# A change to a kernel

A Trainium2 kernel in raw Bass. Each change is traced through the code before it is run; then its result is given, and at the end why.

## The inputs

From the reference program:

~~~python
D_MODEL = 1024
BATCH = 1
SEQ = 256
DEPTH = 2
GRID_W = 64
CTX_LEN = 256
N_EVEN = (DEPTH + 1) // 2
N_ODD = DEPTH // 2
C_HYENA = D_MODEL // 2
C_NA = D_MODEL - C_HYENA
NA_HEAD_DIM = 32
NA_HEADS = C_NA // NA_HEAD_DIM
NA_WIN_R = 8
NA_WIN_C = 16
NA_QB = 16
NA_BAND = NA_QB + NA_WIN_C
HYENA_ORDER = 2
HYENA_SHORT = 3
HYENA_EMB = 33
HYENA_BANDS = (HYENA_EMB - 1) // 2
HYENA_FILTER_HID = 64
HYENA_FAST_DECAY = 0.3
HYENA_SLOW_DECAY = 1.5
HYENA_TARGET = 1e-2
F_GROUPS = 4
D_FF = 2816
N_EXPERTS = 8
TOP_K = 2
D_FF_EXPERT = 3584
N_MOD = 6
EPS = 1e-6
NEG_INF = -1e30
N_MIXERS = 2
N_RET = (DEPTH + 1) // 2
N_S5 = DEPTH // 2
RET_HEADS = 4
RET_DK = D_MODEL // RET_HEADS
RET_DV = 2 * RET_DK
RET_QK = RET_HEADS * RET_DK
RET_V = RET_HEADS * RET_DV
RET_PROJ = 2 * RET_QK + 2 * RET_V
RET_CHUNK = 128
ROPE_BASE = 10000.0
S5_GROUP = 16
S5_GROUPS = D_MODEL // S5_GROUP
S5_STATE = 64
DT_MIN = 1e-3
DT_MAX = 1e-1
CONV_W = 3
_drawn_inputs = setup_inputs
def setup_inputs(seed=0):
    out = dict(first_inputs(seed))
    for name, value in second_inputs(seed + 1).items():
        if name != "x":
            out[name + "_2"] = value
    return out
def setup_inputs(seed=0):
    import zlib
    import numpy as np
    out = dict(_drawn_inputs(seed))
    spreads = {}
    factors = {'hy_f_b1': 2.96,
     'hy_f_b2': 3.605,
     'na_rpb': 4.767,
     's5_lam_re_2': 64.0,
     's5_log_dt_2': 120.672,
     's5_b_re_2': 192.016,
     's5_b_im_2': 23.382,
     's5_c_re_2': 172.856,
     's5_c_im_2': 25.269,
     'ffn_conv_b_2': 5.171,
     'final_norm_g_2': 22.693,
     'hy_f_freq': 3.258,
     's5_lam_im_2': 5.511,
     'hy_short_b': 2.702,
     'b_router': 2.708}
    for name, (base, spread) in spreads.items():
        noise = np.random.default_rng([zlib.crc32(name.encode()), seed]).standard_normal(out[name].shape)
        drawn = base * np.exp(spread * noise) if base else spread * noise
        out[name] = __import__('jax').numpy.asarray(drawn.astype(out[name].dtype))
    for name, factor in factors.items():
        out[name] = (out[name] * factor).astype(out[name].dtype)
    return out
~~~

## The kernel

This version passes the check below. Parts that the changes do not touch are left out, as marked.

~~~python
import math
from contextlib import ExitStack
import numpy as np
import concourse.bass as bass
from concourse import mybir
F32 = mybir.dt.float32
F32R = mybir.dt.float32r
I32 = mybir.dt.int32
U32 = mybir.dt.uint32
ACT = mybir.ActivationFunctionType
ALU = mybir.AluOpType
AX = mybir.AxisListType
P = 128
D = 1024
KD = D // P
SEQ = 256
# ... lines 17 to 19 left out
BANK = 512
# ... lines 21 to 26 left out
GRID_W = 64
GRID_R = SEQ // GRID_W
WIN_R, WIN_C = 8, 16
RPB_R, RPB_C = 2 * WIN_R - 1, 2 * WIN_C - 1
# ... lines 31 to 35 left out
FFE = 3584
# ... lines 37 to 42 left out
RING = 7
TILE = 2048
# ... lines 45 to 53 left out
    def step(self, ins, sem=None):
        sem = sem or self.own
# ... lines 56 to 58 left out
    def link(self, ins, sem=None):
# ... lines 60 to 67 left out
class Stream:
    def __init__(self, items, landed, done, earlier, done_earlier):
        self.items, self.landed, self.done = items, landed, done
        self.earlier, self.done_earlier = earlier, done_earlier
        self.first = {}
        for i, it in enumerate(items):
            self.first.setdefault(it[0], i)
    def need(self, pe, i):
        pe.wait_ge(self.landed[i % RING], 16 * (self.earlier[i % RING] + i // RING + 1))
    def wait_done(self, eng, i):
        eng.wait_ge(self.done, self.done_earlier + i + 1)
ADA_GROUPS = N_MOD * D // TILE
# ... lines 80 to 85 left out
def row_tiles(name, w):
    rows = TILE * P // w.shape[1]
    return [(name, w[rows * j:rows * (j + 1), :], rows // P) for j in range(w.shape[0] // rows)]
MOE_CHUNKS = FFE // BANK
MOE_STEPS = MOE_CHUNKS + 2
def moe_order():
    order = []
# ... lines 93 to 97 left out
NARROW_BLOCKS = [(0, 1)] + [(c, 2) for c in range(1, MOE_CHUNKS, 2)]
BLOCK_STEPS = len(NARROW_BLOCKS) + 2
def pair_order():
    order = [("L", kind, 0, h) for kind in ("w1", "w3") for h in range(2)]
    order += [("H", kind, 0, h) for kind in ("w1", "w3") for h in range(2)]
    for c in range(1, MOE_STEPS):
        for kind, chunk in (("w1", c), ("w2", c - 2), ("w3", c)):
            if 0 <= chunk < MOE_CHUNKS:
                order += [(who, kind, chunk, h) for who in "HL" for h in range(2)]
    return order
def block_tiles(s):
    return 2 * NARROW_BLOCKS[s][1]
def block_upto(s):
    return sum(n for _, n in NARROW_BLOCKS[:s + 1])
def block_order():
    order = []
    for s in range(BLOCK_STEPS):
        for name, block in (("w1", s), ("w2", s - 2), ("w3", s)):
# ... lines 116 to 121 stand in the diff
            return ctx.enter_context(nc.sbuf_tensor(name, shape, dt))
        sems = {}
        def sem(name):
            if name not in sems:
                sems[name] = ctx.enter_context(nc.semaphore(name))
            return sems[name]
# ... lines 128 to 143 left out
        landed = [sem(f"landed{i}") for i in range(RING)]
        sa = Stream(items, landed, sem("tiles_done"), [0] * RING, 0)
        moe_first = len(items)
# ... lines 147 to 149 left out
        def conv_ffn_tiles(layer):
            tiles = []
# ... lines 152 to 168 left out
        X = sb("X", [P, TT, D])
        h_at = nc.sbuf_base
        H = sb("H", [P, TT, D])
        HT = sb("HT", [P, KD, SEQ])
# ... lines 173 to 179 left out
        ident = sb("ident", [P, P])
# ... lines 181 to 187 left out
        PS = [ctx.enter_context(nc.psum_tensor(f"bank{i}", [P, BANK], F32)) for i in range(8)]
        def at(off, *shape, parts=P):
            n = int(np.prod(shape))
            assert off + n <= ARENA
            v = arena[0:parts, off:off + n]
            names = "abcd"[:len(shape)]
            if len(shape) > 1:
                v = v.rearrange(f"p ({' '.join(names)}) -> p {' '.join(names)}",
                                **{k: s for k, s in zip(names[1:], shape[1:])})
            return v
        def slot(i):
            return ring[:, i % RING, :]
        def cols_of(i, k):
            return slot(i).rearrange("p (k n) -> p k n", k=k)
        def bank(i, a=None):
            return PS[i][:, :] if a is None else PS[i][:, :].rearrange("p (a b) -> p a b", a=a)
# ... lines 204 to 228 left out
        QT = at(3072, 4, SEQ)
# ... lines 230 to 241 left out
        HCT = at(8192, KD, SEQ)
# ... lines 243 to 271 left out
        SIL = [at(5632 + 512 * i, 2, SEQ) for i in range(2)]
# ... lines 273 to 296 left out
        def parts(name, at_byte, off, *shape):
            return nc.alloc_sbuf_tensor_at(name, [P, *shape], F32R, offset=at_byte + 4 * off)
        E8 = EXPERTS
        NARROW, WIDE, EXTRA = 64, P, 32
        MIDDLE = NARROW + EXTRA
# ... lines 302 to 304 left out
        NEXT = 2 * COLS
        CAND = 2 * E8
        SPLIT = 4
        HALF = TILE // 2
        WH = [parts(f"w_high{i}", arena_at, HALF * i, HALF) for i in range(SPLIT)]
        WL = [parts(f"w_low{i}", arena_at, HALF * (SPLIT + i), HALF) for i in range(SPLIT)]
# ... lines 311 to 317 stand in the diff
        XGX = at(11520, KD, EXTRA)
        XGH = parts("tokens_high", ad_at, 0, KD, P)
        XGL = parts("tokens_low", ad_at, D, KD, P)
        PMH, PMLX = at(11776, TT, P), at(20480, TT, NARROW + EXTRA)
        PML, PMX = PMLX[:, :, 0:NARROW], PMLX[:, :, NARROW:NARROW + EXTRA]
        PGW, PGN, PGX = (at(12096 + 256 * i, TT, P) for i in range(3))
        PGT = at(12864, 2, SEQ)
        PGTX = at(13376, SEQ)
        YE, YEX, YEN = at(13632, D), at(14656, SEQ), at(16768, BANK)
        GTN, GTX = at(14912, BANK), at(15424, SEQ)
        WR = at(15680, KD, EXPERTS)
        BR8 = at(15744, EXPERTS)
        IOTA, IOTAN, IOTAX, BEFORE = (at(15752 + P * i, P) for i in range(4))
        LOGITS = at(16384, SEQ, parts=E8)
        CUR = at(17280, 4, TT)
# ... lines 333 to 339 stand in the diff
        PW = at(16268, 6, TT)
        hidden = HT[:, :, :].rearrange("p a b -> p (a b)")
        MS = [hidden[:, BANK * i:BANK * (i + 1)] for i in range(2)]
        MSX = [hidden[:, D + P * i:D + P * (i + 1)] for i in range(2)]
        MSN = [hidden[:, D + SEQ * (i + 1):D + SEQ * (i + 2)] for i in range(2)]
# ... lines 345 to 351 stand in the diff
            return v if len(shape) == 1 else v.rearrange("p (a b) -> p a b", b=shape[1])
        LG, M8, IDXF, MASK = (in_ad(TT * E8 * i, TT, E8) for i in range(4))
        IDX = in_ad(TT * E8 * 4, TT, E8).bitcast(U32)
        OH = [in_ad(TT * E8 * (5 + i), TT, E8) for i in range(2)]
        SLOT, GATE, GT1 = (in_ad(TT * E8 * (7 + i), TT, E8) for i in range(3))
# ... lines 357 to 381 left out
        HID_HIGH = parts("hid_high", arena_at, 0, FF_CHUNKS, SEQ)
# ... lines 383 to 394 left out
        def ret_halves(first, last):
            return [(2 * (i - 2) + h, i, h) for i in range(first, last) for h in range(2)]
# ... lines 397 to 400 left out
        NT = len(moe_tiles)
        HALVES = 2 * NT
        tile_at = {t: i for i, t in enumerate(moe_tiles)}
        block_list = block_order()
        block_at = {t: i for i, t in enumerate(block_list)}
# ... lines 406 to 412 stand in the diff
            return 2 * tile_at[kind, c, 0] + q
        def all_rounds(eng, narrow, mid, wide):
            eng.wait_ge(sem("route_ready"), 4)
            n_first, n_mid, n_wide = (eng.value_load(small_i[0:1, i:i + 1], min_val=1, max_val=most) for i, most in enumerate((7, 7, 5)))
            with eng.Fori(0, n_first) as g:
# ... lines 418 to 425 left out
        def tile_landed(eng, g, i):
            j = moe_first + i
            eng.wait_ge(sa.landed[j % RING], g * (16 * NT // RING) + 16 * (j // RING + 1))
        def tile_wait(eng, g, i):
            eng.wait_ge(sem("tile_used"), g * NT + (RING + i + 1))
        def used_wait(eng, j, half):
            eng.wait_ge(sem("w_used"), j * HALVES + (USED_FREE + half + 1))
        def block_load(sp, e, i):
            kind, s, h = block_list[i]
            c, n = NARROW_BLOCKS[s]
            j = moe_first + i
            if kind == "w2":
                src = A["moe_w2"][0].rearrange("e r n -> (e r) n")[bass.ds(e * FFE + (BANK * c + 256 * h), 256), :]
                ins = sp.dma_start(cols_of(j, 2), src.rearrange("(p k) n -> p k n", k=2))
            else:
                rows = BANK // n
# ... lines 442 to 455 stand in the diff
            ins.then_inc(sa.landed[j % RING], 16)
        def moe_sync(sp):
            def expert(g):
                return sp.value_load(EXPERT_AT[0:1, bass.ds(g, 1)], min_val=0, max_val=EXPERTS - 1)
            def narrow(g):
                e = expert(g)
                for i in range(NT):
                    tile_wait(sp, g, i - RING)
                    block_load(sp, e, i)
            def mid(p, r, g):
# ... lines 466 to 477 stand in the diff
            tile_wait(sp, rounds, last - 2 * NT)
        def moe_pool(pool, gain):
            gain("moe", A["norm_g"][1, 1])
            pool.wait_ge(sem("x_ready"), 3)
            pool.dma_start(WR, A["w_router"]).then_inc(sem("route_landed"), 16)
# ... lines 483 to 486 left out
        def moe_tensor(pe, mod_rows):
# ... lines 488 to 501 left out
            for k in range(KD):
                mod_rows(sa, 2, 1, k, k + 1, 5)
                if k >= KD - RING:
                    pe.matmul(PS[6][:, 1:2], ident[:, :], ones[:, 0:1], start=True, stop=True).then_inc(sem("tile_used"), 1)
            pe.matmul(PS[6][:, 0:1], ident[:, :], ones[:, 0:1], start=True, stop=True).then_inc(sem("w_used"), USED_FREE)
# ... lines 507 to 528 left out
            def narrow(g):
                def up(kind, s, b):
                    chunks = NARROW_BLOCKS[s][1]
                    ks, cols = 4 // chunks, SEQ * chunks
# ... lines 533 to 540 left out
                        mm.then_inc(sem("tile_used"), 1)
                pe.wait_ge(sem("light_x"), g + 1)
                pe.wait_ge(sem("xg_high"), g + 1)
                for s in range(BLOCK_STEPS):
                    if s < BLOCKS:
                        if s >= 2:
                            pe.wait_ge(sem("moe_silu"), g * MOE_CHUNKS + block_upto(s - 2))
# ... lines 548 to 552 left out
                    if 1 <= s <= BLOCKS:
                        if s == 1:
                            pe.wait_ge(sem("pgt_ready"), g + 1)
                        else:
                            pe.wait_ge(sem("hid_turned"), g * MOE_CHUNKS + block_upto(s - 2))
                        pe.wait_ge(sem("moe_hid"), g * MOE_CHUNKS + block_upto(s - 1))
                        chunks = NARROW_BLOCKS[s - 1][1]
# ... lines 560 to 562 left out
                        mm.then_inc(sem("moe_turned"), chunks)
                    if s == BLOCKS:
                        pe.wait_ge(sem("moe_silu"), g * MOE_CHUNKS + MOE_CHUNKS)
# ... lines 566 to 568 left out
                    if s >= 2:
                        pe.wait_ge(sem("hid_turned"), g * MOE_CHUNKS + block_upto(s - 2))
                        for h in range(block_tiles(s - 2)):
                            i = block_at["w2", s - 2, h]
                            tile_landed(pe, g, i)
                            w = cols_of(moe_first + i, 2)
                            group, b = divmod(2 * h, 2 * NARROW_BLOCKS[s - 2][1])
                            for k in range(2):
                                for n in range(2):
                                    mm = pe.matmul(PS[4][64 * n:64 * n + 64, :], MHTN[s % 2][:, b + k, 64 * group:64 * group + 64],
                                                   w[:, k, BANK * n:BANK * n + BANK],
                                                   start=s == 2 and h + k == 0, stop=i == NT - 1 and k == 1)
                            mm.then_inc(sem("tile_used"), 1)
                    if s < BLOCKS:
                        up("w3", s, 2 + s % 2)
                pe.wait_ge(sem("ye_ready"), g + 1)
                for t in range(TT):
                    for n in range(2):
# ... lines 587 to 605 stand in the diff
                    for n in range(4):
                        rows = slice(32 * n, 32 * n + 32)
                        if kind == "w2":
                            q = 2 * h + k
                            mm = pe.matmul(out[rows, :], hid[c % 2][:, 32 * q:32 * q + 32], w[:, k, SEQ * n:SEQ * n + SEQ],
                                           start=c + q == 0, stop=c == MOE_CHUNKS - 1 and q == 3)
                        else:
                            o = w1 if kind == "w1" else w3
                            mm = pe.matmul(o[rows, :], tokens[:, 4 * h + k, :], w[:, k, P * n:P * n + P],
                                           start=h + k == 0, stop=h == 1 and k == 3)
                return mm
            def gates_to_rows(r, heavy, light, extra):
# ... lines 618 to 621 left out
                turn_gates(XSUM, extra).then_inc(sem("gate_turned"), 1)
            def scatter_quarter(gates, y, odd, last):
                for t in range(TT):
                    for n in range(2):
                        x = 2 * n + (odd + t) % 2
                        o = SEQ * (x % 2)
                        mm = pe.matmul(PS[4 + 2 * t + n][:, o:o + SEQ], gates[32 * x:32 * x + 32, P * t:P * t + P], y[32 * x:32 * x + 32, :],
                                       start=False, stop=last)
                return mm
            def scatter_half(gates, y, first):
                for t in range(TT):
                    for n in range(2):
                        mm = pe.matmul(bank(4 + 2 * t + n), gates[64 * n:64 * n + 64, P * t:P * t + P], y[64 * n:64 * n + 64, :],
# ... lines 635 to 687 stand in the diff
                pe.wait_ge(sem("ye_ready"), r + 1)
                scatter_half(PGT[:, 0, :], YE[:, 0:BANK], True)
                scatter_half(PGT[:, 1, :], YEN, False).then_inc(sem("part_scattered"), 1)
                pe.wait_ge(sem("part_scattered"), p * 3 + 1)
                scatter_quarter(PGTX, YEX, 0, False).then_inc(sem("part_scattered"), 2)
                pe.wait_ge(sem("part_scattered"), p * 3 + 3)
                scatter_quarter(PGTX, YEX, 1, True).then_inc(sem("scattered"), 1)
            def wide(j, p, r, g):
                def main(kind, c, q):
# ... lines 697 to 699 left out
                    for m in range(2):
                        if kind == "w2":
                            high, low, k, b = MHTH[c % 2], MHTL[c % 2], q, 4 + m
                            first, last = c == 0 and q == 0, c == MOE_CHUNKS - 1 and q == 3
                        else:
                            high, low, k, b = XGH, XGL, 2 * q + m, 0 if kind == "w1" else 1
                            first, last = k == 0, k == KD - 1
                        cols = slice(BANK * m, BANK * m + BANK)
# ... lines 708 to 711 left out
                def extra(kind, c, h):
                    quarter_part(kind, c, h, pair_at["H", kind, c, h], XGX, MHTX, XW1, XW3, XSUM).then_inc(sem("tile_used"), 1)
                def light(kind, c, h):
                    i = pair_at["L", kind, c, h]
                    tile_landed(pe, g, i)
                    quarter_part(kind, c, h, i, XGF[:, :, 0:EXTRA], MHTL4, YW1, YW3, YSUM).then_inc(sem("tile_used"), 1)
                def turn_hidden(c):
                    pe.wait_ge(sem("moe_hid"), r * MOE_CHUNKS + (c + 1))
                    for q in range(4):
                        pe.transpose(PS[1][:, P * q:P * q + P], MS[c % 2][:, P * q:P * q + P], ident[:, :])
                    pe.transpose(XW3, MSX[c % 2], ident[:, :])
                    pe.transpose(YW3, MSN[c % 2][:, 0:P], ident[:, :]).then_inc(sem("moe_turned"), 1)
                def tiles(kind, c, turned=None):
                    for q in range(2):
                        main(kind, c, q)
                    if turned is not None:
                        turn_hidden(turned)
                    extra(kind, c, 0)
                    for q in range(2, 4):
                        main(kind, c, q)
                    extra(kind, c, 1)
                    for h in range(2):
                        light(kind, c, h)
# ... lines 735 to 737 left out
                        pe.wait_ge(sem("xg_high"), r + 1)
# ... lines 739 to 749 left out
                        pe.wait_ge(sem("moe_silu"), r * MOE_CHUNKS + c)
                        tiles("w1", c, c - 1)
# ... lines 752 to 755 left out
                        pe.wait_ge(sem("hid_turned"), r * MOE_CHUNKS + (c - 1))
                        tiles("w2", c - 2, MOE_CHUNKS - 1 if c == MOE_CHUNKS else None)
                    if c < MOE_CHUNKS:
                        pe.wait_ge(sem("hid_turned"), r * MOE_CHUNKS + c)
                        pe.wait_ge(sem("pair_low"), j * MOE_CHUNKS + c)
                        tiles("w3", c)
# ... lines 762 to 764 left out
                pe.wait_ge(sem("ye_ready"), r + 1)
# ... lines 766 to 778 left out
            pe.wait_ge(sem("xg_high"), turns + 1)
            pe.matmul(PS[2][:, 0:1], ident[:, :], ones[:, 0:1], start=True, stop=True).then_inc(sem("moe_done"), 1)
            pe.wait_ge(sem("moe_added"), 1)
        def moe_scalar(act, ch):
            act.wait_ge(sem("route_counted"), 1)
            ch.step(act.activation(LOGITS, PS[0][0:E8, 0:SEQ], ACT.Copy), sem("pair_exp"))
# ... lines 785 to 787 left out
            def tokens_first():
                act.wait_ge(sem("light_gathered"), 1)
                for i in range(2):
                    ins = act.activation(XGF[:, 4 * i:4 * i + 4, :], PS[2 + i][:, 0:SEQ].rearrange("p (k n) -> p k n", k=4), ACT.Copy)
                ins.then_inc(sem("light_x"), 1)
            def tokens_small(r):
                act.wait_ge(sem("light_gathered"), r + 1)
                for i in range(2):
                    small = PS[2 + i][:, 0:4 * (NARROW + EXTRA)].rearrange("p (k n) -> p k n", k=4)
                    act.activation(XGF[:, 4 * i:4 * i + 4, :], small[:, :, 0:NARROW], ACT.Copy)
                    ins = act.activation(XGX[:, 4 * i:4 * i + 4, :], small[:, :, NARROW:NARROW + EXTRA], ACT.Copy)
                ins.then_inc(sem("light_x"), 1)
            def tokens_heavy(r):
                act.wait_ge(sem("heavy_gathered"), r + 1)
                for i in range(2):
                    ins = act.activation(XGH[:, 4 * i:4 * i + 4, :], bank(i, 4), ACT.Copy)
                ins.then_inc(sem("xg_high"), 1)
            tokens_first()
            def narrow(g):
                for s in range(BLOCK_STEPS - 1):
                    if s < BLOCKS:
                        tile_wait(act, g, block_at["w1", s, block_tiles(s) - 1])
                        if s >= 2:
                            act.wait_ge(sem("moe_turned"), g * MOE_CHUNKS + block_upto(s - 2))
                        chunks = NARROW_BLOCKS[s][1]
                        m = slice(0, SEQ * chunks)
                        act.activation(MS[s % 2][:, m], PS[s % 2][:, m], ACT.Silu).then_inc(sem("moe_silu"), chunks)
                    if s >= 1:
                        act.wait_ge(sem("moe_turned"), g * MOE_CHUNKS + block_upto(s - 1))
                        if s >= 3:
                            tile_wait(act, g, block_at["w2", s - 3, block_tiles(s - 3) - 1])
                        chunks = NARROW_BLOCKS[s - 1][1]
                        m = slice(0, 2 * chunks)
                        act.activation(MHTN[(s - 1) % 2][:, m, :], bank(7, 4)[:, m, :], ACT.Copy).then_inc(sem("hid_turned"), chunks)
# ... lines 822 to 845 stand in the diff
                def split(kind, c, first=0, last=4):
                    for q in range(first, last):
                        half = half_of(kind, c, q)
                        i = pair_at["H", kind, c, q // 2]
                        if q % 2 == 0:
                            tile_landed(act, g, i)
                        used_wait(act, j, half - SPLIT)
                        act.activation(WH[half % SPLIT][:, :], slot(moe_first + i)[:, HALF * (q % 2):HALF * (q % 2) + HALF], ACT.Copy)\
                            .then_inc(sem("w_high"), 1)
                def silu(c):
                    used_wait(act, j, half_of("w1", c, 3))
                    if c >= 2:
                        act.wait_ge(sem("moe_turned"), r * MOE_CHUNKS + (c - 1))
                    act.activation(MS[c % 2], bank(0), ACT.Silu)
                    tile_wait(act, g, max(pair_at[who, "w1", c, 1] for who in "HL"))
                    act.activation(MSX[c % 2], XW1, ACT.Silu)
                    act.activation(MSN[c % 2][:, 0:P], YW1, ACT.Silu).then_inc(sem("moe_silu"), 1)
                def hidden_high(c):
                    act.wait_ge(sem("moe_turned"), r * MOE_CHUNKS + (c + 1))
                    act.activation(MHTX[c % 2], XW3, ACT.Copy)
                    act.activation(MHTH[c % 2][:, :, :], bank(1, 4), ACT.Copy).then_inc(sem("pair_high"), 1)
                    act.activation(MHTL4[c % 2], YW3, ACT.Copy).then_inc(sem("hid_turned"), 1)
# ... lines 868 to 887 left out
        def moe_vector(dve, ch, mod_ready):
# ... lines 889 to 924 left out
            last = slice(CAND - 1, CAND)
# ... lines 926 to 963 left out
            for t in range(TT):
                ins = dve.tensor_scalar(PML[:, t, :], IOTA[:, 0:NARROW], CUR[:, 0, t:t + 1], None, ALU.is_equal)
# ... lines 966 to 978 left out
            def pick(lk, light, heavy):
# ... lines 980 to 982 left out
                for t in range(TT):
# ... lines 984 to 993 left out
                    ins = dve.tensor_scalar(PMH[:, t, :], IOTA, where, None, ALU.is_equal)
                ins.then_inc(sem("pick_ready"), 1)
            def tokens_mid(r):
                dve.wait_ge(sem("xg_high"), r + 1)
# ... lines 998 to 1000 left out
                dve.wait_ge(sem("xg_high"), r + 1)
# ... lines 1002 to 1005 left out
            for t in range(TT):
                ins = dve.tensor_scalar(PGN[:, t, :], IOTAN, CUR[:, 0, t:t + 1], CUR[:, 1, t:t + 1], ALU.is_equal, ALU.mult)
            ins.then_inc(sem("pick_ready"), 1)
            link(dve.memset(PGT, 0.0), sem("xg_high"))
# ... lines 1010 to 1017 left out
            def add_scattered():
                for t in range(TT):
                    for n in range(2):
                        x = X[:, t, BANK * n:BANK * n + BANK]
                        ins = dve.tensor_tensor(out=x, in0=x, in1=bank(4 + 2 * t + n), op=ALU.add)
# ... lines 1023 to 1029 left out
            def narrow(g):
# ... lines 1031 to 1033 left out
                for s in range(BLOCKS):
                    tile_wait(dve, g, block_at["w3", s, block_tiles(s) - 1])
                    dve.wait_ge(sem("moe_silu"), g * MOE_CHUNKS + block_upto(s))
                    chunks = NARROW_BLOCKS[s][1]
                    m = MS[s % 2][:, 0:SEQ * chunks]
                    dve.tensor_tensor(out=m, in0=m, in1=PS[2 + s % 2][:, 0:SEQ * chunks], op=ALU.mult).then_inc(sem("moe_hid"), chunks)
                    if s == 1:
                        next_pick(g, g + 1)
                tile_wait(dve, g, NT - 1)
                dve.tensor_tensor(out=YEN, in0=bank(4), in1=GTN, op=ALU.mult).then_inc(sem("ye_ready"), 1)
                dve.wait_ge(sem("x_added"), g + 1)
            def take_gates(r):
                dve.wait_ge(sem("gate_turned"), r + 1)
# ... lines 1047 to 1072 stand in the diff
                    for q in range(first, last):
                        half = half_of(kind, c, q)
                        i = moe_first + pair_at["H", kind, c, q // 2]
                        dve.wait_ge(sem("w_high"), j * HALVES + (half + 1))
                        dve.tensor_tensor(out=WL[half % SPLIT][:, :], in0=slot(i)[:, HALF * (q % 2):HALF * (q % 2) + HALF],
                                          in1=WH[half % SPLIT][:, :], op=ALU.subtract).then_inc(sem("w_lo"), 1)
                def gated(c):
                    used_wait(dve, j, half_of("w3", c, 3))
                    dve.wait_ge(sem("moe_silu"), r * MOE_CHUNKS + (c + 1))
                    dve.tensor_tensor(out=MS[c % 2], in0=MS[c % 2], in1=bank(1), op=ALU.mult)
                    tile_wait(dve, g, max(pair_at[who, "w3", c, 1] for who in "HL"))
                    dve.tensor_tensor(out=MSX[c % 2], in0=MSX[c % 2], in1=XW3, op=ALU.mult)
                    dve.tensor_tensor(out=MSN[c % 2][:, 0:P], in0=MSN[c % 2][:, 0:P], in1=YW3, op=ALU.mult).then_inc(sem("moe_hid"), 1)
# ... lines 1086 to 1116 left out
                tile_wait(dve, g, pair_at["H", "w2", MOE_CHUNKS - 1, 1])
                dve.tensor_tensor(out=YEX, in0=XSUM, in1=GTX, op=ALU.mult)
                tile_wait(dve, g, 2 * NT - 1)
                dve.tensor_tensor(out=YEN[:, 0:SEQ], in0=YSUM, in1=GTX, op=ALU.mult).then_inc(sem("ye_ready"), 1)
# ... lines 1121 to 1128 left out
        QR = at(3072, 2 * RET_HEADS, SEQ)
        KR = at(5120, 2 * RET_HEADS, SEQ)
        RV = at(7168, TT, RET_HEADS, RET_DV)
        SG = at(11264, TT, RET_HEADS, RET_DV)
# ... lines 1133 to 1160 left out
        SW = [at(13824 + 512 * i, 2, SEQ) for i in range(4)]
# ... lines 1162 to 1238 left out
        def s5_vector(dve, ch, tt, ts, stt, to_period, take_columns, normalise, turn_evac_cols, mod_ready, mod_here):
# ... lines 1240 to 1261 left out
            for h in range(2):
                tiles = slice(16 * h, 16 * h + 16)
# ... lines 1264 to 1296 left out
            for i in range(S5_STEPS):
# ... lines 1298 to 1313 left out
                for s in range(2):
                    for m in range(2):
                        c = slice(P * m, P * m + P)
                        ins = dve.tensor_tensor_scan(SW[i % 4][:, s, c], mag[:, j + m:j + m + 1].to_broadcast([P, P]), bu[:, 1 - s, c],
# ... lines 1318 to 1338 left out
        block = ctx.enter_context(nc.Block())
        @block.sync
        def _(sp):
            def load(st, i, after=None):
                if i >= RING:
                    st.wait_done(sp, i - RING)
                name, src, k = st.items[i]
# ... lines 1346 to 1369 left out
        def _(pool):
# ... lines 1371 to 1378 left out
            def mod_bias(a, groups):
                given = A["b_ada"][a:a + 1, :] if a < 2 else A["ada_b_2"][a - 2:a - 1, :]
                rows = given.rearrange("o (g j n) -> o g j n", g=ADA_GROUPS, j=4)
# ... lines 1382 to 1389 left out
            def bias_load(gi):
                t, h0 = gi // 4, 4 * (gi % 4)
                for rr in range(2):
                    for h in range(4):
                        off = ((h0 + h) * RPB_R + WIN_R - 1 - (2 * t + rr)) * RPB_C + WIN_C - GRID_W
                        src = bass.AP(A["na_rpb"].tensor, off, [[1, GRID_W], [RPB_C, GRID_R], [1, GRID_W]])
# ... lines 1396 to 1424 left out
        def _(pe):
            def turn_columns(o, scale, shift, given=None):
                rows = [scale, shift] + ([given] if given is not None else [])
# ... lines 1428 to 1442 left out
            def turned(name):
# ... lines 1444 to 1607 left out
            for h in range(2):
                sa.need(pe, base + h)
                w = cols_of(base + h, 4)
                for s in range(4):
                    src = HT if s < 2 else HCT
# ... lines 1613 to 1854 left out
            def s5_in(i):
                t, q, half, j = s5_step(i)
                rows = slice(64 * half, 64 * half + 64)
# ... lines 1858 to 2560 left out
    key = np.arange(GRID_W)[None, :]
# ... lines 2562 to 2595 left out
    cols = [by_partition(x["c"]), by_partition(x["c_ctx"]), by_partition(x["c_2"]),
            by_partition(x["hy_short_w"][0]), by_partition(x["hy_short_b"]), by_partition(x["hy_skip"][0]),
            states(x["s5_lam_re_2"][0]), states(x["s5_lam_im_2"][0]), dt, by_partition(x["s5_d_2"]),
            by_partition(x["ffn_conv_w_2"][0, :, 0]), by_partition(x["ffn_conv_w_2"][1, :, 0]),
            by_partition(x["ffn_conv_b_2"])]
    out["vectors"] = np.ascontiguousarray(np.concatenate(cols, 1))
    for name, src in (("s5_b_re", "s5_b_re_2"), ("s5_b_im", "s5_b_im_2")):
# ... lines 2603 to 2607 left out
    for name, src in (("s5_c_re", "s5_c_re_2"), ("s5_c_im", "s5_c_im_2")):
# ... lines 2609 to 2614 left out
def kernel(**inputs):
# ... lines 2616 to 2619 left out
    given = {name[3:]: nc.dram_tensor(name, a.shape, mybir.dt.from_np(a.dtype), kind="ExternalInput").ap()
# ... lines 2621 to 2625 left out
~~~

## The check

Each version is built for the chip and then run in the instruction-level simulator with its race detector on. The run must end, and the outputs must be finite and agree with the reference within bounds. A version can fail by a data race, a semaphore race, a deadlock, NaN or inf, wrong values, a read of memory that it has not written, or a refusal by the build. The simulator fills memory that was never written with NaN and refuses most reads of bytes that still belong to an earlier tile. The race detector takes semaphore waits and drains, with what follows from them, as order. Queue order serves between TensorE's matmuls and transposes, except in the row-tile case below; on another engine it does not order a compute instruction's write after an earlier compute instruction's read, whatever the distance. It also counts as data races, when nothing orders them, two engines on one PSUM bank and 32-partition quadrant, reads included; two matmuls from different row tiles of one tiling mode into one bank and quadrant; and two Pool instructions in which different Q7 cores both read or both write the same 16 partitions, the cores being counted from each operand's start partition. A wait on an engine's compute instruction covers its earlier compute instructions. Most reads of SBUF or PSUM bytes last written under another tensor's name are refused, padding included.

## Change 1, to the kernel above

~~~diff
--- before.py
+++ after.py
@@ -116,6 +116,14 @@
             if 0 <= block < len(NARROW_BLOCKS):
                 order += [(name, block, h) for h in range(block_tiles(block))]
     return order
+def mid_order():
+    order = []
+    for s in range(BLOCK_STEPS):
+        for name, block in (("w1", s), ("w2", s - 2), ("w3", s)):
+            if 0 <= block < len(NARROW_BLOCKS):
+                order += [(who, name, block, h) for who in "LH" for h in range(block_tiles(block))]
+    first = [t for t in order if t[1] != "w2" and t[2] == 0]
+    return sorted(first, key=lambda t: t[0], reverse=True) + order[len(first):]
 def build(nc, A, out):
     with ExitStack() as ctx:
         def sb(name, shape, dt=F32):
@@ -311,7 +319,6 @@
         MHTH = [parts(f"hidden_high{i}", arena_at, 8192 + 512 * i, 4, P) for i in range(2)]
         MHTL = [parts(f"hidden_low{i}", arena_at, 9216 + 512 * i, 4, P) for i in range(2)]
         MHTN = [at(off, 4, P) for off in (10240, 8192)]
-        MHTP = [at(10240 + SEQ * i, 2, P) for i in range(2)]
         MHTX = [at(10752 + P * i, P) for i in range(2)]
         MHTL4 = [at(10240 + SEQ * i, P) for i in range(2)]
         XGF = at(11008, KD, NARROW)
@@ -333,7 +340,8 @@
         PGM, PGMX, PGL = (at(17288 + 256 * i, TT, P) for i in range(3))
         IOTAM, IOTAL = at(18056, P), at(18184, P)
         XGM = at(18312, KD, MIDDLE)
-        MHTM = [at(19080 + SEQ * i, 2, P) for i in range(2)]
+        MID_H, MID_L = ([at(off + BANK * i, 4, P) for i in range(2)] for off in (0, 2 * BANK))
+        MID_X = [at(4 * BANK + SEQ * i, 2, P) for i in range(2)]
         AT_POS, AT_TMP = at(19592, COLS, CAND), at(19880, COLS, CAND)
         KINDS = at(20168, 12, CAND)
         EXPERT_AT = at(20360, 32).bitcast(I32)
@@ -345,7 +353,11 @@
         XW1, XW3, XSUM = PS[2][:, 0:P], PS[3][:, 0:P], PS[6][:, 0:SEQ]
         LW1, LW3 = PS[2][:, SEQ:BANK], PS[3][:, SEQ:BANK]
         YW1, YW3, YSUM = PS[2][:, SEQ:SEQ + P], PS[3][:, SEQ:SEQ + P], PS[7][:, 0:SEQ]
-        HW1, HW3 = PS[0][:, 0:SEQ], PS[1][:, 0:SEQ]
+        MID_SUM = {("L", "w1"): PS[2], ("L", "w3"): PS[3], ("H", "w1"): PS[0], ("H", "w3"): PS[1],
+                   ("X", "w1"): PS[5][:, 0:SEQ], ("X", "w3"): PS[5][:, SEQ:BANK], ("L", "w2"): PS[7], ("H", "w2"): PS[4], ("X", "w2"): XSUM}
+        def mid_sum(who, kind, s):
+            return PS[4][:, 0:SEQ] if (who, kind, s) == ("X", "w3", 0) else MID_SUM[who, kind]
+        MID_HID = {"H": hidden[:, 0:BANK], "L": hidden[:, BANK:D], "X": hidden[:, D:D + SEQ]}
         def in_ad(off, *shape):
             n = int(np.prod(shape))
             v = AD[:, 4 * D + off:4 * D + off + n]
@@ -406,7 +418,9 @@
         BLOCKS = len(NARROW_BLOCKS)
         pair_list = pair_order()
         pair_at = {t: i for i, t in enumerate(pair_list)}
-        assert len(block_list) == NT and len(pair_list) == 2 * NT
+        mid_list = mid_order()
+        mid_at = {t: i for i, t in enumerate(mid_list)}
+        assert len(block_list) == NT and len(pair_list) == 2 * NT and len(mid_at) == 2 * NT
         assert [t[1:] for t in pair_list if t[0] == "H"] == moe_tiles
         USED_FREE = SPLIT
         def half_of(kind, c, q):
@@ -442,14 +456,26 @@
                 src = A["moe_" + kind][0].rearrange("e r n -> (e r) n")[bass.ds(e * D + rows * h, rows), BANK * c:BANK * (c + n)]
                 ins = sp.dma_start(cols_of(j, rows // P), src.rearrange("(k p) n -> p k n", p=P))
             ins.then_inc(sa.landed[j % RING], 16)
-        def pair_load(sp, light, heavy, i, light_rows):
+        def mid_load(sp, light, heavy, i):
+            who, kind, s, h = mid_list[i]
+            e = light if who == "L" else heavy
+            c, n = NARROW_BLOCKS[s]
+            j = moe_first + i
+            if kind == "w2":
+                src = A["moe_w2"][0].rearrange("e r n -> (e r) n")[bass.ds(e * FFE + (BANK * c + 256 * h), 256), :]
+                ins = sp.dma_start(cols_of(j, 2), src.rearrange("(k p) n -> p k n" if n == 1 else "(p k) n -> p k n", k=2))
+            else:
+                rows = BANK // n
+                src = A["moe_" + kind][0].rearrange("e r n -> (e r) n")[bass.ds(e * D + rows * h, rows), BANK * c:BANK * (c + n)]
+                ins = sp.dma_start(cols_of(j, rows // P), src.rearrange("(k p) n -> p k n", p=P))
+            ins.then_inc(sa.landed[j % RING], 16)
+        def pair_load(sp, light, heavy, i):
             who, kind, c, h = pair_list[i]
             e = light if who == "L" else heavy
             j = moe_first + i
             if kind == "w2":
                 src = A["moe_w2"][0].rearrange("e r n -> (e r) n")[bass.ds(e * FFE + (BANK * c + 256 * h), 256), :]
-                src = src.rearrange(light_rows if who == "L" else "(k p) n -> p k n", k=2)
-                ins = sp.dma_start(cols_of(j, 2), src)
+                ins = sp.dma_start(cols_of(j, 2), src.rearrange("(k p) n -> p k n", p=P))
             else:
                 src = A["moe_" + kind][0].rearrange("e r n -> (e r) n")[bass.ds(e * D + BANK * h, BANK), BANK * c:BANK * (c + 1)]
                 ins = sp.dma_start(cols_of(j, 4), src.rearrange("(k p) n -> p k n", p=P))
@@ -466,12 +492,12 @@
                 light, heavy = expert(g), expert(g + 1)
                 for i in range(2 * NT):
                     tile_wait(sp, g, i - RING)
-                    pair_load(sp, light, heavy, i, "(p k) n -> p k n")
+                    mid_load(sp, light, heavy, i)
             def wide(j, p, r, g):
                 light, heavy = expert(g), expert(g + 1)
                 for i in range(2 * NT):
                     tile_wait(sp, g, i - RING)
-                    pair_load(sp, light, heavy, i, "(k p) n -> p k n")
+                    pair_load(sp, light, heavy, i)
             return all_rounds(sp, narrow, mid, wide)[1]
         def ring_left(sp, rounds, i):
             last = next(n for n in range(2 * NT - RING, 2 * NT) if (moe_first + n) % RING == i)
@@ -587,19 +613,6 @@
                         mm = pe.matmul(bank(4 + 2 * t + n), PGT[64 * n:64 * n + 64, 1, P * t:P * t + P], YEN[64 * n:64 * n + 64, :],
                                        start=True, stop=True)
                 mm.then_inc(sem("scattered"), 1)
-            def half_part(kind, c, h, i, tokens, hid, w1, w3, out):
-                w = cols_of(moe_first + i, 2 if kind == "w2" else 4)
-                for k in range(2 if kind == "w2" else 4):
-                    for n in range(2):
-                        rows = slice(64 * n, 64 * n + 64)
-                        if kind == "w2":
-                            mm = pe.matmul(out[rows, :], hid[c % 2][:, k, 64 * h:64 * h + 64], w[:, k, BANK * n:BANK * n + BANK],
-                                           start=c + h + k == 0, stop=c == MOE_CHUNKS - 1 and h + k == 2)
-                        else:
-                            o = w1 if kind == "w1" else w3
-                            mm = pe.matmul(o[rows, :], tokens[:, 4 * h + k, :], w[:, k, SEQ * n:SEQ * n + SEQ],
-                                           start=h + k == 0, stop=h == 1 and k == 3)
-                return mm
             def quarter_part(kind, c, h, i, tokens, hid, w1, w3, out):
                 w = cols_of(moe_first + i, 2 if kind == "w2" else 4)
                 for k in range(2 if kind == "w2" else 4):
@@ -635,53 +648,91 @@
                                        start=first, stop=False)
                 return mm
             def mid(p, r, g):
-                def heavy(kind, c, h):
-                    i = pair_at["H", kind, c, h]
+                def half_group(who, kind, s, h, w):
+                    chunks = NARROW_BLOCKS[s][1]
+                    ks = 2 if kind == "w2" else 4 // chunks
+                    for k in range(ks):
+                        for n in range(2):
+                            rows = slice(64 * n, 64 * n + 64)
+                            if kind == "w2":
+                                group, b = divmod(2 * h, 2 * chunks)
+                                hid = (MID_L if who == "L" else MID_H)[s % 2][:, b + k, 64 * group:64 * group + 64]
+                                mm = pe.matmul(MID_SUM[who, kind][rows, :], hid, w[:, k, BANK * n:BANK * n + BANK],
+                                               start=s + h + k == 0, stop=s == BLOCKS - 1 and h == block_tiles(s) - 1 and k == 1)
+                            else:
+                                cols = SEQ * chunks
+                                tokens = XGF[:, ks * h + k, :] if who == "L" else XGM[:, ks * h + k, 0:NARROW]
+                                mm = pe.matmul(MID_SUM[who, kind][rows, 0:cols], tokens, w[:, k, cols * n:cols * n + cols],
+                                               start=h + k == 0, stop=ks * h + k == KD - 1)
+                    return mm
+                def quarter_group(kind, s, h, w):
+                    chunks = NARROW_BLOCKS[s][1]
+                    ks = 2 if kind == "w2" else 4 // chunks
+                    for k in range(ks):
+                        for n in range(4):
+                            rows = slice(32 * n, 32 * n + 32)
+                            if kind == "w2":
+                                q, b = (2 * h + k, 0) if chunks == 1 else (h, k)
+                                mm = pe.matmul(XSUM[rows, :], MID_X[s % 2][:, b, 32 * q:32 * q + 32], w[:, k, SEQ * n:SEQ * n + SEQ],
+                                               start=s + h + k == 0, stop=s == BLOCKS - 1 and h == block_tiles(s) - 1 and k == 1)
+                            else:
+                                cols = P * chunks
+                                mm = pe.matmul(mid_sum("X", kind, s)[rows, 0:cols], XGM[:, ks * h + k, NARROW:MIDDLE], w[:, k, cols * n:cols * n + cols],
+                                               start=h + k == 0, stop=ks * h + k == KD - 1)
+                    return mm
+                def weights(who, kind, s, h):
+                    i = mid_at[who, kind, s, h]
                     tile_landed(pe, g, i)
-                    half_part(kind, c, h, i, XGM[:, :, 0:NARROW], MHTM, HW1, HW3, PS[4])
-                    quarter_part(kind, c, h, i, XGM[:, :, NARROW:MIDDLE], MHTX, XW1, XW3, XSUM).then_inc(sem("tile_used"), 1)
-                def light(kind, c, h):
-                    i = pair_at["L", kind, c, h]
-                    tile_landed(pe, g, i)
-                    half_part(kind, c, h, i, XGF, MHTP, LW1, LW3, PS[7]).then_inc(sem("tile_used"), 1)
-                def turn_hidden(c):
-                    pe.wait_ge(sem("moe_hid"), r * MOE_CHUNKS + (c + 1))
-                    for b in range(2):
-                        pe.transpose(HW3[:, P * b:P * b + P], MS[c % 2][:, P * b:P * b + P], ident[:, :])
-                    pe.transpose(XW3, MSX[c % 2], ident[:, :])
-                    for b in range(2):
-                        mm = pe.transpose(LW3[:, P * b:P * b + P], MSN[c % 2][:, b:b + SEQ - 1:2], ident[:, :])
-                    mm.then_inc(sem("moe_turned"), 1)
-                def tiles(kind, c, turned=None):
-                    heavy(kind, c, 0)
-                    if turned is not None:
-                        turn_hidden(turned)
-                    heavy(kind, c, 1)
-                    for h in range(2):
-                        light(kind, c, h)
+                    return cols_of(moe_first + i, 2 if kind == "w2" else 4 // NARROW_BLOCKS[s][1])
+                def light(kind, s, first=0, last=None):
+                    for h in range(block_tiles(s))[first:last]:
+                        half_group("L", kind, s, h, weights("L", kind, s, h)).then_inc(sem("tile_used"), 1)
+                def heavy(kind, s):
+                    for h in range(block_tiles(s)):
+                        w = weights("H", kind, s, h)
+                        half_group("H", kind, s, h, w)
+                        quarter_group(kind, s, h, w).then_inc(sem("tile_used"), 1)
+                def turn_hidden(s):
+                    pe.wait_ge(sem("moe_hid"), r * MOE_CHUNKS + block_upto(s))
+                    chunks = NARROW_BLOCKS[s][1]
+                    for b in range(chunks):
+                        cols = slice(0, P) if chunks == 1 else slice(b, b + SEQ - 1, 2)
+                        pe.transpose(PS[5][:, SEQ + P * b:SEQ + P * b + P], MID_HID["X"][:, cols], ident[:, :])
+                    for who, dst in (("H", PS[1]), ("L", PS[3])):
+                        for b in range(2 * chunks):
+                            o = SEQ * (b // 2)
+                            cols = slice(P * b, P * b + P) if chunks == 1 else slice(o + b % 2, o + b % 2 + SEQ - 1, 2)
+                            mm = pe.transpose(dst[:, P * b:P * b + P], MID_HID[who][:, cols], ident[:, :])
+                    mm.then_inc(sem("moe_turned"), chunks)
                 pe.wait_ge(sem("light_x"), r + 1)
-                for kind in ("w1", "w3"):
-                    if kind == "w3":
-                        pe.wait_ge(sem("xg_high"), r + 1)
-                    for h in range(2):
-                        light(kind, 0, h)
+                light("w1", 0)
+                pe.wait_ge(sem("xg_high"), r + 1)
+                light("w3", 0)
                 gates_to_rows(r, PGM, PGN, PGMX)
                 pe.wait_ge(sem("heavy_x"), p + 1)
-                for kind in ("w1", "w3"):
-                    for h in range(2):
-                        heavy(kind, 0, h)
-                for c in range(1, MOE_STEPS):
-                    if c < MOE_CHUNKS:
-                        pe.wait_ge(sem("moe_silu"), r * MOE_CHUNKS + c)
-                        tiles("w1", c, c - 1)
-                    if c == 2:
+                heavy("w1", 0)
+                heavy("w3", 0)
+                for s in range(1, BLOCK_STEPS):
+                    if s < BLOCKS:
+                        pe.wait_ge(sem("moe_silu"), r * MOE_CHUNKS + block_upto(s - 1))
+                        light("w1", s, 0, 2)
+                        turn_hidden(s - 1)
+                        light("w1", s, 2)
+                        pe.wait_ge(sem("hid_turned"), r * MOE_CHUNKS + block_upto(s - 1))
+                        heavy("w1", s)
+                    if s == 2:
                         pe.wait_ge(sem("pgt_ready"), r + 1)
-                    if c >= 2:
-                        pe.wait_ge(sem("hid_turned"), r * MOE_CHUNKS + (c - 1))
-                        tiles("w2", c - 2, MOE_CHUNKS - 1 if c == MOE_CHUNKS else None)
-                    if c < MOE_CHUNKS:
-                        pe.wait_ge(sem("hid_turned"), r * MOE_CHUNKS + c)
-                        tiles("w3", c)
+                    if s >= 2:
+                        pe.wait_ge(sem("hid_turned"), r * MOE_CHUNKS + block_upto(s - 2))
+                        light("w2", s - 2, 0, 2)
+                        if s == BLOCKS:
+                            turn_hidden(s - 1)
+                        light("w2", s - 2, 2)
+                        heavy("w2", s - 2)
+                    if s < BLOCKS:
+                        light("w3", s)
+                        pe.wait_ge(sem("moe_silu"), r * MOE_CHUNKS + block_upto(s))
+                        heavy("w3", s)
                 pe.wait_ge(sem("pick_ready"), r + 2)
                 gather_small(NARROW + EXTRA)
                 gather_heavy()
@@ -822,24 +873,30 @@
                 tokens_small(g + 1)
                 tokens_heavy(g)
             def mid(p, r, g):
-                def silu(c):
-                    tile_wait(act, g, pair_at["H", "w1", c, 1])
-                    if c >= 2:
-                        act.wait_ge(sem("moe_turned"), r * MOE_CHUNKS + (c - 1))
-                    act.activation(MS[c % 2][:, 0:SEQ], HW1, ACT.Silu)
-                    tile_wait(act, g, max(pair_at[who, "w1", c, 1] for who in "HL"))
-                    act.activation(MSX[c % 2], XW1, ACT.Silu)
-                    act.activation(MSN[c % 2], LW1, ACT.Silu).then_inc(sem("moe_silu"), 1)
-                def hidden_turned(c):
-                    act.wait_ge(sem("moe_turned"), r * MOE_CHUNKS + (c + 1))
-                    act.activation(MHTX[c % 2], XW3, ACT.Copy)
-                    act.activation(MHTM[c % 2], HW3.rearrange("p (a b) -> p a b", a=2), ACT.Copy)
-                    act.activation(MHTP[c % 2], LW3.rearrange("p (a b) -> p a b", a=2), ACT.Copy).then_inc(sem("hid_turned"), 1)
+                def silu(s):
+                    chunks = NARROW_BLOCKS[s][1]
+                    if s >= 1:
+                        act.wait_ge(sem("moe_turned"), r * MOE_CHUNKS + block_upto(s - 1))
+                    tile_wait(act, g, mid_at["L", "w1", s, block_tiles(s) - 1])
+                    act.activation(MID_HID["L"][:, 0:SEQ * chunks], MID_SUM["L", "w1"][:, 0:SEQ * chunks], ACT.Silu)
+                    tile_wait(act, g, mid_at["H", "w1", s, block_tiles(s) - 1])
+                    act.activation(MID_HID["H"][:, 0:SEQ * chunks], MID_SUM["H", "w1"][:, 0:SEQ * chunks], ACT.Silu)
+                    act.activation(MID_HID["X"][:, 0:P * chunks], MID_SUM["X", "w1"][:, 0:P * chunks], ACT.Silu).then_inc(sem("moe_silu"), chunks)
+                def hidden_turned(s):
+                    chunks = NARROW_BLOCKS[s][1]
+                    act.wait_ge(sem("moe_turned"), r * MOE_CHUNKS + block_upto(s))
+                    if s >= 2:
+                        tile_wait(act, g, mid_at["H", "w2", s - 2, block_tiles(s - 2) - 1])
+                    x = slice(0, P * chunks)
+                    act.activation(MID_X[s % 2].rearrange("p a b -> p (a b)")[:, x], PS[5][:, SEQ:SEQ + P * chunks], ACT.Copy)
+                    x = slice(0, SEQ * chunks)
+                    act.activation(MID_H[s % 2].rearrange("p a b -> p (a b)")[:, x], PS[1][:, x], ACT.Copy)
+                    act.activation(MID_L[s % 2].rearrange("p a b -> p (a b)")[:, x], PS[3][:, x], ACT.Copy).then_inc(sem("hid_turned"), chunks)
                 silu(0)
-                for c in range(1, MOE_CHUNKS + 1):
-                    hidden_turned(c - 1)
-                    if c < MOE_CHUNKS:
-                        silu(c)
+                for s in range(1, BLOCKS + 1):
+                    hidden_turned(s - 1)
+                    if s < BLOCKS:
+                        silu(s)
                 tokens_small(r + 1)
                 tokens_heavy(r)
             def wide(j, p, r, g):
@@ -1047,26 +1104,27 @@
                 dve.tensor_copy(PGTX, XSUM)
                 dve.tensor_copy(PGT, bank(7, 2)).then_inc(sem("pgt_ready"), 1)
             def mid(p, r, g):
-                def gated(c):
-                    tile_wait(dve, g, pair_at["H", "w3", c, 1])
-                    dve.wait_ge(sem("moe_silu"), r * MOE_CHUNKS + (c + 1))
-                    m = MS[c % 2][:, 0:SEQ]
-                    dve.tensor_tensor(out=m, in0=m, in1=HW3, op=ALU.mult)
-                    tile_wait(dve, g, max(pair_at[who, "w3", c, 1] for who in "HL"))
-                    dve.tensor_tensor(out=MSX[c % 2], in0=MSX[c % 2], in1=XW3, op=ALU.mult)
-                    dve.tensor_tensor(out=MSN[c % 2], in0=MSN[c % 2], in1=LW3, op=ALU.mult).then_inc(sem("moe_hid"), 1)
+                def gated(s):
+                    chunks = NARROW_BLOCKS[s][1]
+                    dve.wait_ge(sem("moe_silu"), r * MOE_CHUNKS + block_upto(s))
+                    for who, cols in (("L", SEQ * chunks), ("H", SEQ * chunks), ("X", P * chunks)):
+                        if who != "X":
+                            tile_wait(dve, g, mid_at[who, "w3", s, block_tiles(s) - 1])
+                        m = MID_HID[who][:, 0:cols]
+                        ins = dve.tensor_tensor(out=m, in0=m, in1=mid_sum(who, "w3", s)[:, 0:cols], op=ALU.mult)
+                    ins.then_inc(sem("moe_hid"), chunks)
                 begin_round(r)
                 tokens_mid(r)
                 take_gates(r)
-                for c in range(MOE_CHUNKS):
-                    gated(c)
-                    if c == 2:
+                for s in range(BLOCKS):
+                    gated(s)
+                    if s == 1:
                         next_pick(r, g + 2)
-                tile_wait(dve, g, pair_at["H", "w2", MOE_CHUNKS - 1, 1])
+                tile_wait(dve, g, mid_at["L", "w2", BLOCKS - 1, block_tiles(BLOCKS - 1) - 1])
+                dve.tensor_tensor(out=YEN, in0=bank(7), in1=GTN, op=ALU.mult)
+                tile_wait(dve, g, 2 * NT - 1)
                 dve.tensor_tensor(out=YE[:, 0:BANK], in0=bank(4), in1=GTN, op=ALU.mult)
-                dve.tensor_tensor(out=YEX, in0=XSUM, in1=GTX, op=ALU.mult)
-                tile_wait(dve, g, 2 * NT - 1)
-                dve.tensor_tensor(out=YEN, in0=bank(7), in1=GTN, op=ALU.mult).then_inc(sem("ye_ready"), 1)
+                dve.tensor_tensor(out=YEX, in0=XSUM, in1=GTX, op=ALU.mult).then_inc(sem("ye_ready"), 1)
                 dve.wait_ge(sem("x_added"), r + 1)
             def wide(j, p, r, g):
                 def split(kind, c, first=0, last=4):
~~~

### Trace

1. The hunks in order.
 - `mid_order()`: the tile order of a mid round.
 - `MHTP` goes. `MHTM` becomes `MID_H`, `MID_L` and `MID_X` at arena words 0 to 2559.
 - `HW1`/`HW3` give way to `MID_SUM` (banks 0 to 7), `mid_sum` and `MID_HID` (words 0 to 1279 of `hidden`).
 - `mid_list`, `mid_at` and an assert.
 - `mid_load`; `pair_load` loses its row argument; the sync `mid` calls `mid_load`.
 - PE: `half_part` goes and `mid` is rewritten in blocks. ACT: `silu` and `hidden_turned` by block. DVE: `gated` by block, `next_pick` at s=1, and the final products reordered.

2. Order of tiles. `MOE_CHUNKS`=7, so `NARROW_BLOCKS`=[(0,1),(1,2),(3,2),(5,2)], `BLOCKS`=4, `BLOCK_STEPS`=6 and `NT`=42. At s=0 `order` holds 8 entries, all of block 0 and none of them w2, so `first` is exactly that prefix. The stable reverse sort gives L w1, L w3, H w1, H w3. PE issues `light("w1",0)`, `light("w3",0)`, `heavy("w1",0)`, `heavy("w3",0)`: the same. At s=1 the list has L w1 ×4, H w1 ×4, L w3 ×4, H w3 ×4. At s=2 w2 of block 0 (2+2 tiles) sits between. At s=4 and 5 only w2 of blocks 2 and 3 remain. PE walks the same sequence. The total is 84 and the assert holds. 84/7=12 loads per slot, which fits `g*(16*NT//RING)` with g advancing by 2.

3. Up-projection shapes. For a two-chunk block a tile has 256 rows × 1024 columns, viewed as [P,2,1024]. `cols`=512, n=0,1 covers 1024 columns, and the output of 512 fp32 is one bank. Tokens `ks*h+k` with ks=2, h=0..3 run 0 to 7, with start at 0 and stop at 7. The 32-row part has `cols`=256, n=0..3, again 1024 columns. Each row group starts its own quadrants, so no `first_mm` clears a sibling group.

4. Does the w2 layout match the transposes? With one chunk, row group n holds features 256n..; transpose b gives 256n+128b+p. Tile h under "(k p)" gives 256h+128k+p, with `divmod(2*h,2)`=(h,0): equal. With two chunks, group n holds 512n..; transpose b takes 512n+256(b//2)+2p+b%2. Tile h=3 under "(p k)" is 768+2p+k, and `divmod(6,4)`=(1,2) reads group 1, b=2+k: 512+256+2p+k. Equal. For X with one chunk, q=2h+k against 128q+p; with two, q=h, b=k against 256h+2p+k. Both agree. The slice `o+b%2 : o+b%2+255 : 2` has 128 elements.

5. Who wrote `MID_H/L/X` before the first read? `hidden_turned(0)` writes 256 words of each big buffer and 128 of `MID_X[0]`; w2 of block 0 reads b 0..1 and X b=0 only. Blocks 1 to 3 write everything they read. All go through `arena`, so the writing name is the reading name. These words overlap `w_high0..2`, which belong to the wide rounds; those follow mid. Can ACT's first wide `split` overwrite them while w2 reads? ACT first passes `tokens_heavy(r)`, which waits for `heavy_gathered`, raised by `gather_heavy()` after the last w2. PE order covers the reads. Within a round, `hidden_turned(s)` for s≥2 waits for the last H tile of w2 s-2, which follows its L tiles. `turn_hidden(s)` comes at step s+1 and that w2 at step s, so the wait makes no cycle.

6. `MID_HID` is single-buffered now. `silu(s)` waits for `moe_turned` at `block_upto(s-1)` before overwriting. That increment sits on the last transpose, after X, H and L were read, and those followed `moe_hid`, so DVE has finished too. For s=0 the preceding round's ACT waited for its last `moe_turned`. Closed.

7. Banks 2 and 3. `light("w1",s)` writes bank 2 after `moe_silu` at `block_upto(s-1)`. `turn_hidden` writes bank 3 after `moe_hid`, so `gated(s-1)` has read it; `light("w3",s)` writes it after `hid_turned` at `block_upto(s-1)`. Banks 0 and 1 follow the same waits.

8. Bank 5 is shared by X w1 and X w3 in the same quadrants. At s=0 could X w3 collide with ACT reading X w1? `mid_sum` sends that sum to bank 4. At s=1..3 PE waits for `moe_silu` at `block_upto(s)` before `heavy("w3", s)`. ACT needs only H w1 of s, already issued, so nothing cycles. The transposes into bank 5 follow `moe_hid`; `heavy("w1",s)` follows `hid_turned`. Each start clears bits of a finished sum only, and the Trainium skill's PSUM page says the clear leaves data.

9. Banks 4 and 5 are now written earlier, before `pgt_ready`. Might the previous round's scattered sums still be unread? `heavy("w1",0)` waits for `heavy_x` at p+1, and DVE runs `begin_round(r)` before `tokens_mid(r)`. Both bodies are partly left out, as is `gates_to_rows`. The printed order places the wait after `begin_round`; `gates_to_rows` also puts its turned gates into banks 6 and 7 even earlier, which needs the same adds finished. No printed line contradicts it. The next write of bank 4, w2 at s=2, follows `turn_hidden(0)` and its `moe_hid` wait, so DVE has read X w3 there.

10. Banks 6 and 7 are written by w2 at s=2 after `pgt_ready`. At s=4 `turn_hidden(3)` falls inside the light w2 group in bank 7, but it writes banks 1, 3 and 5 only; ACT copies those while PE writes 7, 4 and 6. The gathers after step 5 follow its `hid_turned` wait, so banks 0 to 3 are free.

11. Counts. Increments of 1+2+2+2=7 per round match `r*MOE_CHUNKS`. Each heavy tile raises `tile_used` once, on its quarter part; light once: 84. `moe_silu`, `moe_hid`, `moe_turned`, `hid_turned` and `tile_used` each keep one incrementing engine. DVE waits L w3, then H w3, in issue order. At the end it waits for the last L w2 tile (index 79), reads bank 7 while PE writes 4 and 6, then waits for 83 and reads 4 and 6. `ye_ready` sits on the last product.

12. Deadlock across engines at s=1: PE needs `moe_silu` 1, then `moe_hid` 1. DVE reaches `gated(0)` after `take_gates`, whose `gate_turned` PE issued before its `heavy_x` wait. ACT then copies and raises `hid_turned`; PE goes on with H w1. `silu(1)` has its turn count and waits for tiles already in order. `next_pick` at s=1 has the same place as in `narrow`; its body is left out.

13. Build legality: the outputs of the rewritten w1, w3 and w2 matmuls start at 0/32/64/96 with M=32 or 64; for the race detector, K=128 in all of them, so there are no different row tiles among them. `MID_SUM` values are handles or slices, and each is indexed in two dimensions. `range(...)[first:last]` with two tiles gives [0,1], then an empty range. `pair_load` uses "(k p)" with p=128, so k=2.

14. Nothing fails on the printed lines. The riskiest new access is the early write of banks 4 and 5, closed by `pe.wait_ge(sem("heavy_x"), p + 1)` behind `begin_round(r)`, with the shared bank 5 next, closed by the `moe_silu` wait. The forecast is a pass, with the left-out bodies as the remaining doubt.

Verdict before the run: it passes the check (chance of passing: 84 in 100).

### Result

The version passed the check. It also gave the right result on a Trainium2 chip.

## Why change 1 passed

A near version failed with a data race:

~~~text
PsumBankConflict: PSUM bank conflict (core 0): Activation READ(bank5) and the earlier PE WRITE(bank5) both use PSUM bank 5, partitions 0-31, and nothing orders them: the earlier instruction is PE instruction #3055 and engine Activation is only synchronized with PE instructions through #3046.
Prior Instruction I-6065 :  PE Matmult out=[dt.float32@bank5_set+256:[[512, 32], [1, 128]]] in=[dt.float32@ring_set+8192:[[14336, 128], [1, 128]], dt.float32@arena_set+18376:[[22528, 128], [1, 32]]] start_tensor_calc=True stop_tensor_calc=False tile_size=(128, 32) tile_position=(0, 0) 
[cut]
~~~

From that version to this one:

~~~diff
--- before.py
+++ after.py
@@ -356,4 +356,6 @@
         MID_SUM = {("L", "w1"): PS[2], ("L", "w3"): PS[3], ("H", "w1"): PS[0], ("H", "w3"): PS[1],
                    ("X", "w1"): PS[5][:, 0:SEQ], ("X", "w3"): PS[5][:, SEQ:BANK], ("L", "w2"): PS[7], ("H", "w2"): PS[4], ("X", "w2"): XSUM}
+        def mid_sum(who, kind, s):
+            return PS[4][:, 0:SEQ] if (who, kind, s) == ("X", "w3", 0) else MID_SUM[who, kind]
         MID_HID = {"H": hidden[:, 0:BANK], "L": hidden[:, BANK:D], "X": hidden[:, D:D + SEQ]}
         def in_ad(off, *shape):
@@ -676,5 +678,5 @@
                             else:
                                 cols = P * chunks
-                                mm = pe.matmul(MID_SUM["X", kind][rows, 0:cols], XGM[:, ks * h + k, NARROW:MIDDLE], w[:, k, cols * n:cols * n + cols],
+                                mm = pe.matmul(mid_sum("X", kind, s)[rows, 0:cols], XGM[:, ks * h + k, NARROW:MIDDLE], w[:, k, cols * n:cols * n + cols],
                                                start=h + k == 0, stop=ks * h + k == KD - 1)
                     return mm
@@ -730,4 +732,5 @@
                     if s < BLOCKS:
                         light("w3", s)
+                        pe.wait_ge(sem("moe_silu"), r * MOE_CHUNKS + block_upto(s))
                         heavy("w3", s)
                 pe.wait_ge(sem("pick_ready"), r + 2)
@@ -1109,5 +1112,5 @@
                             tile_wait(dve, g, mid_at[who, "w3", s, block_tiles(s) - 1])
                         m = MID_HID[who][:, 0:cols]
-                        ins = dve.tensor_tensor(out=m, in0=m, in1=MID_SUM[who, "w3"][:, 0:cols], op=ALU.mult)
+                        ins = dve.tensor_tensor(out=m, in0=m, in1=mid_sum(who, "w3", s)[:, 0:cols], op=ALU.mult)
                     ins.then_inc(sem("moe_hid"), chunks)
                 begin_round(r)
~~~

The easiest place to break was bank 5, where `("X", "w1")` and `("X", "w3")` take the two halves of one bank and the same quadrants. The deciding rule, from the check and the PSUM page alike, is that two engines on one bank and quadrant need an order even at disjoint columns.

In the near version's message, PE writes bank 5 at column 256, 128 wide, with tile size (128, 32), position (0, 0) and `start_tensor_calc=True`. Its stationary operand is at arena word 18376 = 18312 + 64, that is `XGM[:, 0, NARROW:MIDDLE]`. So it is the first 32-row matmul of `heavy("w3", 0)`. The Activation read is cut off; likely it is the Silu of the X w1 sum in `silu(0)`, which waited only for the w1 tiles.

For s=0, `mid_sum` moves that sum to `PS[4]`, and `gated` reads it there through the same function. For s=1 to 3, `pe.wait_ge(sem("moe_silu"), r * MOE_CHUNKS + block_upto(s))` stands before `heavy("w3", s)`, and that increment sits on the Silu that reads bank 5. Bank 4 is reused by w2 only at s=2, after `turn_hidden(0)` waited for `moe_hid`.

The trace in hindsight. The forecast was right. Step 8 decided it: it named the bank 5 overlap at s=0 and both guards.

One phrase in step 8 is false: "ACT needs only H w1 of s". For s≥1 `silu(s)` also waits for `moe_turned` at `block_upto(s-1)` and for the last L w1 tile, and `hidden_turned(s-1)` runs first. All of these precede the new wait on PE, so there is still no cycle.

Recounts hold: 42 and 84 tiles, 12 loads per slot, 7 increments per round, index 79, arena words 0 to 2559.

Steps 9 and 12 leaned on left-out bodies (`begin_round`, `gates_to_rows`, `tokens_mid`, `next_pick`). The pass settles those doubts for the simulator, and the chip run gave the right result.

To carry over. When a repacking puts two sums in different columns of one PSUM bank and the same quadrants, check for each block, the first one included, that the engine reading the first sum has signalled before TensorE starts the second or itself waits until TensorE has finished both, or that the second lies in another bank. Then check that the added wait needs nothing issued after it.
